# A change to a kernel

A Trainium2 kernel in raw Bass. Each change is traced through the code before it is run; then its result is given, and at the end why.

## The inputs

From the reference program:

~~~python
D_MODEL = 1024
BATCH = 1
SEQ = 256
DEPTH = 4
DEC_BATCH = 1
DEC_SEQ = 64
PAST_LEN = 128
CHUNK = 64
N_MIXERS = 3
N_A = (DEPTH + 2) // 3
N_B = (DEPTH + 1) // 3
N_C = DEPTH // 3
NORM_EPS = 1e-6
ROPE_THETA = 500000.0
Q_BLOCK = 128
A_HEADS = 16
A_HEAD_DIM = 64
A_KV_HEADS = 2
A_ROT = A_HEAD_DIM // 4
IDX_HEADS = 8
IDX_DIM = 64
IDX_ROT = IDX_DIM // 4
TOPK_MAX = 256
A_O_Q = A_HEADS * A_HEAD_DIM
A_O_K = A_O_Q + A_KV_HEADS * A_HEAD_DIM
A_O_V = A_O_K + A_KV_HEADS * A_HEAD_DIM
A_O_QI = A_O_V + IDX_HEADS * IDX_DIM
A_O_KI = A_O_QI + IDX_DIM
A_IN = A_O_KI + IDX_HEADS
B_HEAD_DIM = 64
B_HEADS = D_MODEL // B_HEAD_DIM
B_DECAY_LORA = 64
B_ICL_LORA = 64
B_GATE_LORA = 128
B_GN_EPS = 64e-5
C_HEADS = 16
C_NOPE = 64
C_ROPE = 32
C_V = 64
C_Q_RANK = 512
C_KV_RANK = 256
C_IN = C_Q_RANK + C_KV_RANK + C_ROPE
D_FF = 2816
CONV_W = 3
kernel_name = 'hybrid_dsa_rwkv7_mla_convffn_step'
F32 = jnp.float32
~~~

The reference program's inputs, by name, type and shape:

~~~text
x_prompt: float32 [1, 256, 1024]
x_sample: float32 [1, 64, 1024]
cache_a_k: float32 [2, 1, 128, 2, 64]
cache_a_v: float32 [2, 1, 128, 2, 64]
cache_a_idx: float32 [2, 1, 128, 64]
state_b_wkv: float32 [1, 1, 16, 64, 64]
state_b_shift: float32 [1, 1, 1024]
cache_c_latent: float32 [1, 1, 128, 256]
cache_c_rope: float32 [1, 1, 128, 32]
state_ffn_conv: float32 [4, 1, 2, 5632]
n_mix: float32 [4, 1024]
n_ffn: float32 [4, 1024]
n_final: float32 [1024]
a_w_in: float32 [2, 1024, 1864]
a_w_out: float32 [2, 1024, 1024]
b_mu: float32 [1, 6, 1024]
b_w_rkv: float32 [1, 3, 1024, 1024]
b_w0: float32 [1, 1024]
b_w1: float32 [1, 1024, 64]
b_w2: float32 [1, 64, 1024]
b_a0: float32 [1, 1024]
b_a1: float32 [1, 1024, 64]
b_a2: float32 [1, 64, 1024]
b_g1: float32 [1, 1024, 128]
b_g2: float32 [1, 128, 1024]
b_k_k: float32 [1, 1024]
b_k_a: float32 [1, 1024]
b_r_k: float32 [1, 16, 64]
b_ln_w: float32 [1, 1024]
b_ln_b: float32 [1, 1024]
b_w_out: float32 [1, 1024, 1024]
c_w_in: float32 [1, 1024, 800]
c_g_q: float32 [1, 512]
c_g_kv: float32 [1, 256]
c_w_uq: float32 [1, 512, 1536]
c_w_ukv: float32 [1, 256, 2048]
c_w_out: float32 [1, 1024, 1024]
f_w_up: float32 [4, 1024, 5632]
f_w_conv: float32 [4, 3, 5632]
f_b_conv: float32 [4, 5632]
f_w_down: float32 [4, 2816, 1024]
~~~

## The kernel

This version passes the check below. Parts that the changes do not touch are left out, as marked.

~~~python
from contextlib import ExitStack
import numpy as np
import concourse.bass as bass
from concourse import mybir
F32 = mybir.dt.float32
F32R = mybir.dt.float32r
ALU = mybir.AluOpType
ACT = mybir.ActivationFunctionType
AX = mybir.AxisListType
D, KD = 1024, 8
SEQ, DEC, PAST = 256, 64, 128
T = DEC + SEQ
KEYS = PAST + T
DEPTH, DFF = 4, 2816
# ... lines 15 to 18 left out
SLOT = 2304
# ... lines 20 to 22 left out
DECAY = -float(np.exp(np.float32(-0.5)))
# ... lines 24 to 26 left out
VOFF, _n = {}, 0
for _name, _rows in VECS:
    VOFF[_name] = _n
    _n += _rows
NVEC = _n
VGROUPS = -(-NVEC // 128)
# ... lines 33 to 39 stand in the diff
    _n += _w
NCONST = _n
def constants():
    c = np.zeros((128, NCONST), np.float32)
    def put(name, a):
        o, w = COFF[name]
        c[:a.shape[0], o:o + w] = a
    put("ident", np.eye(128))
    put("ones", np.ones((128, 128)))
    h = np.arange(128) // 64
    put("headsum", (h[:, None] == h[None, :]).astype(np.float32))
# ... lines 51 to 87 left out
    in1 = np.arange(256)[None, :] < (((q + 128) // 64 + 1) * 64)[:, None]
    put("valid0", np.where(in0, 0.0, INVALID))
    put("valid1", np.where(in1, 0.0, INVALID))
    put("off0", np.where(in0, 0.0, OFF))
    put("off1", np.where(in1, 0.0, OFF))
    same = h[:, None] == h[None, :]
    r, s = np.arange(128)[:, None], np.arange(128)[None, :]
    sub = (r // 16) == (s // 16)
    put("m_diag", (same & sub & (s < r)).astype(np.float32))
    put("m_off", (same & ~sub & (s < r)).astype(np.float32))
# ... lines 98 to 103 stand in the diff
    put("eps", np.broadcast_to(np.array([EPS, 64e-5, 0.0], np.float32), (128, 3)))
    return c
class Slab:
    def __init__(self, kind, idx, kt, w, loads, chunks):
        self.kind, self.idx, self.kt, self.w, self.loads, self.chunks = kind, idx, kt, w, loads, chunks
        self.layer = None
def vec_rows(ap):
    names = "abcdef"[:len(ap.shape)]
    flat = ap if len(ap.shape) == 1 else ap.rearrange(f"{' '.join(names)} -> ({' '.join(names)})")
# ... lines 113 to 115 left out
def build(nc, i_, o_):
# ... lines 117 to 119 left out
    def cols(w, c0, n, k0=0, kt=None):
        kt = kt or w.shape[0] // 128
# ... lines 122 to 176 left out
    with ExitStack() as ctx:
        base = [-(-nc.sbuf_base // 64) * 64]
        def at(name, shape, dt, offset):
            return nc.alloc_sbuf_tensor_at(name, shape, dt, offset=offset)
        def size(shape):
            b = 4
            for x in shape[1:]:
                b *= x
            return -(-b // 64) * 64
        def sb(name, shape, dt=F32):
# ... lines 187 to 189 left out
        def sem(name):
# ... lines 191 to 193 left out
        V = sb("V", [128, VGROUPS * 128])
        raw_at = base[0]
# ... lines 196 to 198 left out
        x_at = base[0]
# ... lines 200 to 209 left out
        over = base[0]
# ... lines 211 to 219 left out
        def C(name, rows=128):
            o, w = COFF[name]
            return con[0:rows, o:o + w]
# ... lines 223 to 238 left out
        QT = take("QT", [128, 2, 2, T])
# ... lines 240 to 243 left out
        PT = take("PT", [128, 1024])
# ... lines 245 to 250 left out
        KT = take("KT", [128, 2, KEYS])
# ... lines 252 to 261 left out
        WI = take("WI", [128, 3, 8])
# ... lines 263 to 279 left out
        LATH, LATL = (t[:, 4 * T:4 * T + 2 * KEYS].rearrange("p (k n) -> p k n", k=2) for t in (XHf, XLf))
        take = region(over)
        HN = take("HN", [128, KD, T])
        XX = take("XX", [128, KD, T])
        MX = take("MX", [128, KD, T])
        R = take("R", [128, KD, T])
        K = take("K", [128, KD, T])
        VV = take("VV", [128, KD, T])
        LW = take("LW", [128, KD, T])
        A = take("A", [128, KD, T])
        G = take("G", [128, KD, T])
        LT = take("LT", [128, T])
        LTg = at("LTg", [128, T], F32, rms_at)
        Dend = take("Dend", [128, KD, 5])
        onemka = take("onemka", [128, KD])
        sho = take("sho", [128, 16])
        shot = take("shot", [16, 128])
        x_take = region(x_at)
        L1 = x_take("L1", [128, KD, 256])
        L2 = x_take("L2", [128, 2, D])
        SS = [at(f"SS{g}", [128, 4, 128], F32, a_) for g, a_ in enumerate((sq_at, rms_at))]
# ... lines 301 to 312 stand in the diff
            sem, "w_hi w_lo mm_done con_in vec_in x_in cache_in stored".split())
        (vt_ready, v_copied, xt_ready, x_done, sq_done, ssq_done, ms_done, rms_done, xn_done) = map(
            sem, "vt_ready v_copied xt_ready x_done sq_done ssq_done ms_done rms_done xn_done".split())
        (u_evac, c2_done, hist_done, ust_done, ffn_step, silu_done, g_done, ust_turned, ust_copied) = map(
            sem, "u_evac c2_done hist_done ust_done ffn_step silu_done g_done ust_turned ust_copied".split())
        (tile_evac, perm_done, cos_done, rope_done, turned, turned_in, rows_out, dots_done, relu_done, score_done,
         mask_done, mask_copied) = map(sem, ("tile_evac perm_done cos_done rope_done turned turned_in rows_out dots_done "
                                             "relu_done score_done mask_done mask_copied").split())
        (qk_done, max_done, exp_done, rsum_done, prob_done, pt_turned, pt_act, pt_dve, pv_done, oh_done, ol_done) = map(
            sem, "qk_done max_done exp_done rsum_done prob_done pt_turned pt_act pt_dve pv_done oh_done ol_done".split())
        rows_turned = sem("rows_turned")
        (dve_c, act_c, pool_c, pads_set, y_turned, y_copied) = map(
            sem, "dve_c act_c pool_c pads_set y_turned y_copied".split())
# ... lines 326 to 356 left out
        for layer in range(DEPTH):
            GAIN[norm_of[layer, "mix"]] = ("n_mix", layer)
            GAIN[norm_of[layer, "ffn"]] = ("n_ffn", layer)
        GAIN[norm_final] = ("n_final", 0)
        TILES = ((0, 64), (64, 128), (192, 128))
        (mix_done, rkv_evac, lora_in, lora_mid, lora_act, lora_out, lora_evac, shift_set, shift_turned, shift_out) = map(
# ... lines 363 to 386 stand in the diff
            if "d" in e_:
                d_ += 1
                DVE_AT[z_] = d_
# ... lines 390 to 399 stand in the diff
        block = ctx.enter_context(nc.Block())
        @block.sync
        def _(sp):
            sp.dma_start(con[:, :], i_["const"]).then_inc(con_in, 16)
            xs, xp = i_["x_sample"][0], i_["x_prompt"][0]
            sp.dma_start(xin[0:64, 0, :], xs).then_inc(x_in, 16)
            sp.dma_start(xin[:, 1, :], xp[0:128]).then_inc(x_in, 16)
            sp.dma_start(xin[:, 2, :], xp[128:256]).then_inc(x_in, 16)
            def load(n, f=None, i=None):
                s = slabs[n]
                for dst, src in s.loads:
                    sp.dma_start(raw[n % 2][:, 0:s.kt * s.w].rearrange("p (k w) -> p k w", w=s.w)[:, :, dst:dst + src.shape[2]],
                                 src).then_inc(w_raw[n % 2], 16)
# ... lines 413 to 417 left out
            while n < N:
# ... lines 419 to 421 left out
                if s.kind == "up":
                    layer = s.layer
                    w = i_["f_w_up"][layer]
                    with sp.Fori(0, NF // 2) as i:
                        for j in range(2):
                            wait_free(i * 2 + (n + j))
                            dst = raw[(n + j) % 2][:, 0:2048].rearrange("p (k w) -> p k w", w=256)
                            for h in range(2):
                                src = w[:, bass.ds((i * 2 + j) * 128 + h * DFF, 128)].rearrange("(k p) n -> p k n", p=128)
# ... lines 431 to 440 left out
        r_, e_, q_, w_ = 0, 0, 0, 0
# ... lines 442 to 453 left out
        def _(pool):
            chain = Chain(pool, pool_c)
# ... lines 456 to 493 left out
            def ffn(layer):
                F0 = NF * layer
                st = V[:, VOFF["state_ffn_conv"] + layer * 88:VOFF["state_ffn_conv"] + layer * 88 + 88].rearrange(
# ... lines 497 to 518 left out
            def pool_rwkv(layer):
                s0 = first_slab[layer, "mix"]
                pool.wait_ge(mm_done, done_after[s0 + 11])
                for dst, src in ((L1[:, :, 0:64], i_["b_w1"][0].rearrange("(k p) n -> p k n", p=128)),
# ... lines 523 to 525 left out
                    pool.dma_start(dst, src).then_inc(lora_in, 16)
# ... lines 527 to 530 left out
                flat = LW[:, :, :].rearrange("p k n -> p (k n)")
                pool.tensor_scalar(flat, flat, DECAY, None, ALU.mult).then_inc(lw_done, 1)
                pool.wait_ge(lora_evac, 24)
                for g in range(2):
                    ins = pool.memset(SS[g][:, :, :], 0.0)
                chain(ins)
                for g in range(2):
                    for e in range(2):
                        src = i_["state_b_wkv"][0, 0].rearrange("(g q e) i j -> g e i q j", g=2, e=2)[g, e]
# ... lines 540 to 564 stand in the diff
                                    store(dst, stg[64 * e:64 * e + 64, :, 64 * e:64 * e + 64])
                                else:
                                    pool.dma_start(dst, stg[64 * e:64 * e + 64, :, 64 * e:64 * e + 64]).then_inc(state_stored, 16)
            def pool_mla(layer):
                E, Rb, Q = E0[layer], R0[layer], Q0[layer]
                pool.wait_ge(x_done, 8 * xs_of[norm_of[layer, "mix"]] + 8)
                chain(pool.memset(cr[:, :], 0.0))
# ... lines 572 to 593 left out
            for layer in range(DEPTH):
                mixer, inst = layer % 3, layer // 3
                if mixer == 0:
# ... lines 597 to 605 left out
                    for z, (c, n_) in enumerate(TILES):
                        pool.wait_ge(rows_out, ROWS_BEFORE[layer] + z + 1)
                        if z == 0:
                            dst = [o_[q][inst, 0] for q in ("a_k_sample", "a_v_sample", "a_idx_sample")]
                        else:
                            dst = [o_[q][inst, 0, 128 * (z - 1):128 * z] for q in ("a_k_prompt", "a_v_prompt", "a_idx_prompt")]
# ... lines 612 to 643 left out
        def _(pe):
            ident, ones = C("ident"), C("ones")
# ... lines 646 to 650 left out
            def product(out, n, c0, xh, xl, m=128, start=True, stop=True, before=None):
                wh, wl = parts(n)
                kt = slabs[n].kt
# ... lines 654 to 663 left out
            def turn(out, in_):
                n_ = in_.shape[0]
                return pe.transpose(out, in_, ident[0:n_, 0:n_])
# ... lines 667 to 684 left out
            def qk(q, qt, kt_of, kdim):
                if q:
                    pe.wait_ge(max_done, q)
                for e in range(2):
                    Q_, K_ = qt(e), kt_of(e)
# ... lines 690 to 769 left out
            def dsa(layer):
# ... lines 771 to 809 left out
                for h in range(8):
                    if h >= 2:
                        pe.wait_ge(relu_done, 8 * inst + h - 1)
                    r_ = slice(64 * (h % 2), 64 * (h % 2) + 64)
# ... lines 814 to 838 left out
            def pe_rwkv(layer, _):
# ... lines 840 to 851 left out
                for a in range(3):
                    r_ = (slice(0, 64), slice(64, 128), slice(0, 128))[a]
                    c_ = (slice(0, 64), slice(64, 128), slice(128, 256))[a]
                    pe.wait_ge(mix_done, 4 + a)
                    for k in range(KD):
                        last = pe.matmul(psum[4 + a][r_, 0:T], L1[:, k, c_], MX[:, k, :], start=(k == 0), stop=(k == KD - 1))
# ... lines 858 to 865 left out
                def head_sums(src, base_, wait, free):
                    for k in range(KD):
                        wait(k)
                        free(k)
                        pe.matmul(psum[k % 4][:, 0:T], C("headsum"), src[:, k, :], start=True, stop=True).then_inc(hs_done, 1)
# ... lines 871 to 873 left out
                head_sums(XX, 8, lambda k: pe.wait_ge(bonus_in, k + 1), lambda k: k < 4 or pe.wait_ge(bonus_out, k - 3))
                pe.wait_ge(state_in, 64)
                pe.wait_ge(rec_ready, 1)
                for g in range(2):
                    for q in range(4):
                        last = turn(psum[4 * g][:, 128 * q:128 * q + 128], SS[g][:, q, :])
# ... lines 880 to 949 stand in the diff
                pe.wait_ge(y_mean, 8)
                head_sums(MX, 24, lambda k: pe.wait_ge(y_sq, k + 1), lambda k: k < 4 or pe.wait_ge(y_root, k - 3))
                pe.wait_ge(y_root, 8)
                mixer_out(layer, lambda k: XH[:, k, :], lambda k: XL[:, k, :], lambda: pe.wait_ge(y_parts, 8))
            def pe_mla(layer, _):
                s0, jn = first_slab[layer, "mix"], norm_of[layer, "mix"]
# ... lines 956 to 984 left out
                for j in range(2):
# ... lines 986 to 988 left out
                    for st, c in enumerate((0, 128, 192, 320)):
                        e_ = 7 + 12 * j + st
                        pe.wait_ge(tile_evac, E + e_ - 1)
                        b = psum[0 if e_ % 2 == 0 else 2]
                        for k in range(2):
# ... lines 994 to 996 left out
                            last = pe.matmul(b[:, 0:512], LATL[:, k, c:c + 128], vh, start=False, stop=(k == 1))
                        last.then_inc(mm_done, 1)
                    for h in range(8):
                        e_ = 11 + 12 * j + h
# ... lines 1001 to 1055 left out
        def _(act):
# ... lines 1057 to 1178 left out
            def dsa(layer):
# ... lines 1180 to 1183 left out
                def evac(t):
# ... lines 1185 to 1187 left out
                    if t == 2:
                        dst = WIf[:, :]
                    elif t == 4:
                        dst = VTf[:, :]
                    else:
# ... lines 1193 to 1196 left out
                        dst = qraw[:, r % 2, :]
# ... lines 1198 to 1224 left out
            def act_rwkv(layer, _):
# ... lines 1226 to 1234 left out
                for a in range(3):
                    r_ = (slice(0, 64), slice(64, 128), slice(0, 128))[a]
# ... lines 1237 to 1239 left out
                    for m in range(KD):
                        act.wait_ge(lora_out, 8 * a + m + 1)
                        ps = psum[(8 * a + m) % 4][:, 0:T]
                        if a < 2:
                            act.activation((LW, A)[a][:, m, :], ps, ACT.Sigmoid, bias=vcol(("b_w0", "b_a0")[a], m)).then_inc(lora_evac, 1)
                        else:
                            act.copy(G[:, m, :], ps).then_inc(lora_evac, 1)
                act.wait_ge(cc_done, 1)
                act.activation(T1[:, :, :], HN[:, :, :], ACT.Exp)
                act.activation(T2[:, :, :], HN[:, :, :], ACT.Exp, scale=-1.0).then_inc(decay_done, 1)
                act.wait_ge(lwp_done, 1)
                act.activation(LW[:, :, :], LW[:, :, :], ACT.Exp).then_inc(prev_done, 1)
                act.wait_ge(kk_raw, 1)
                act.activation(XX[:, :, :], MX[:, :, :], ACT.Square).then_inc(kk_sq, 1)
                for k in range(KD):
                    act.wait_ge(hs_done, k + 1)
# ... lines 1256 to 1281 stand in the diff
                for k in range(KD):
                    act.wait_ge(y_mean, k + 1)
                    act.activation(MX[:, k, :], R[:, k, :], ACT.Square).then_inc(y_sq, 1)
                for k in range(KD):
                    act.wait_ge(hs_done, 24 + k + 1)
                    act.activation(MX[:, k, :], psum[k % 4][:, 0:T], ACT.Sqrt, bias=C("eps")[:, 1:2], scale=1.0 / 64).then_inc(y_root, 1)
                mixer_out(layer)
            def act_mla(layer, _):
# ... lines 1290 to 1293 left out
                def evac(e_, dst, rows, cols_, b):
                    act.wait_ge(mm_done, done + e_ + 1)
                    act.copy(dst, psum[b][0:rows, 0:cols_]).then_inc(tile_evac, 1)
# ... lines 1297 to 1312 left out
                for j in range(2):
                    split_hi(s0 + 4 + j)
                    for st in range(4):
                        e_ = 7 + 12 * j + st
                        evac(e_, VC[:, st, 512 * j:512 * j + 512], 128, 512, 0 if e_ % 2 == 0 else 2)
                    for h in range(8):
                        e_ = 11 + 12 * j + h
# ... lines 1320 to 1351 left out
        def _(dve):
            chain = Chain(dve, dve_c)
            def split_lo(n, count=None):
                s_ = slabs[n]
                dve.wait_ge(w_hi, n + 1 if count is None else count)
                w_ = s_.kt * s_.w
# ... lines 1358 to 1525 left out
            def over_pairs(name, n_=4):
                m_ = C(name)
                return m_.rearrange("p (o n) -> p o n", o=1).to_broadcast([128, n_, m_.shape[1]])
            def dve_rwkv(layer, _):
# ... lines 1530 to 1566 left out
                    ins = dve.tensor_tensor_scan(HN[:, k, :], C("scan_keep"), LW[:, k, :], 0.0, ALU.mult, ALU.add)
# ... lines 1568 to 1586 left out
                for k in range(KD):
                    dve.wait_ge(hs_done, 8 + k + 1)
                    dve.tensor_tensor(XX[:, k, :], psum[k % 4][:, 0:T], VV[:, k, :], ALU.mult).then_inc(bonus_out, 1)
                dve.wait_ge(decay_done, 1)
                dve.tensor_copy(Dend[:, :, :], T1[:, :, 63:T:64])
                dve.tensor_tensor(A[:, :, :], A[:, :, :], T2[:, :, :], ALU.mult)
                dve.tensor_tensor(K[:, :, :], K[:, :, :], T2[:, :, :], ALU.mult)
                dve.tensor_tensor(R[:, :, :], R[:, :, :], T1[:, :, :], ALU.mult)
                dve.wait_ge(prev_done, 1)
                f_ = [t[:, :, :].rearrange("p k n -> p (k n)") for t in (MX, LW)]
# ... lines 1597 to 1647 stand in the diff
                for k in range(KD):
                    dve.wait_ge(hs_done, 16 + k + 1)
                    dve.scalar_tensor_tensor(out=R[:, k, :], in0=psum[k % 4][:, 0:T], scalar=-1.0 / 64, in1=R[:, k, :],
                                             op0=ALU.mult, op1=ALU.add).then_inc(y_mean, 1)
                dve.wait_ge(y_mean, 8)
                dve.wait_ge(z_staged, 4)
                for k in range(KD):
                    dve.wait_ge(y_root, k + 1)
                    chain(dve.reciprocal(MX[:, k, :], MX[:, k, :]))
                    chain(dve.tensor_tensor(R[:, k, :], R[:, k, :], MX[:, k, :], ALU.mult))
# ... lines 1658 to 1661 left out
                    dve.tensor_tensor(XL[:, k, :], MX[:, k, :], XH[:, k, :].bitcast(F32), ALU.subtract).then_inc(y_parts, 1)
# ... lines 1663 to 1739 left out
    arrays, ins, outs = {}, {}, {}
# ... lines 1741 to 1743 left out
        ins[name] = nc.dram_tensor(f"in_{name}", a.shape, F32, kind="ExternalInput").ap()
    arrays["in_const"] = constants()
    ins["const"] = nc.dram_tensor("in_const", arrays["in_const"].shape, F32, kind="ExternalInput").ap()
    for name, shape in _OUTS:
# ... lines 1748 to 1751 left out
~~~

## The check

Each version is built for the chip and then run in the instruction-level simulator with its race detector on. The run must end, and the outputs must be finite and agree with the reference within bounds. A version can fail by a data race, a semaphore race, a deadlock, NaN or inf, wrong values, a read of memory that it has not written, or a refusal by the build. The simulator fills memory that was never written with NaN and refuses most reads of bytes that still belong to an earlier tile.

## Change 1, to the kernel above

~~~diff
--- before.py
+++ after.py
@@ -33,7 +33,8 @@
 CONSTS = [("ident", 128), ("ones", 128), ("headsum", 128), ("perm_a", 128), ("perm_c", 96), ("place", 96),
           ("place_rot", 96), ("cos_a", T), ("sin_a", T), ("cos_c", T), ("sin_c", T), ("valid0", 128),
           ("valid1", 256), ("off0", 128), ("off1", 256), ("m_diag", 128), ("mt_diag", 128), ("m_off", 128),
-          ("mt_strict", 128), ("mt_incl", 64), ("scan_keep", T), ("zero", 192), ("eps", 3)]
+          ("mt_strict", 128), ("mt_incl", 64), ("diag16", 128), ("diag16_st", 64), ("m_off_st", 64),
+          ("ident64_st", 64), ("ident16_st", 16), ("scan_keep", T), ("zero", 192), ("eps", 3)]
 COFF, _n = {}, 0
 for _name, _w in CONSTS:
     COFF[_name] = (_n, _w)
@@ -98,6 +99,12 @@
     put("mt_diag", (same & sub & (r < s)).astype(np.float32))
     put("mt_strict", (same & (r < s)).astype(np.float32))
     put("mt_incl", ((r % 64) <= np.arange(64)[None, :]).astype(np.float32))
+    st, c64 = (np.arange(128) % 64)[:, None], np.arange(64)[None, :]
+    put("diag16", (same & sub).astype(np.float32))
+    put("diag16_st", ((st // 16) == (c64 // 16)).astype(np.float32))
+    put("m_off_st", (((st // 16) != (c64 // 16)) & (c64 < st)).astype(np.float32))
+    put("ident64_st", (st == c64).astype(np.float32))
+    put("ident16_st", ((st % 16) == np.arange(16)[None, :]).astype(np.float32))
     keep = np.ones((128, T), np.float32)
     keep[:, ::CHUNK] = 0.0
     put("scan_keep", keep)
@@ -301,12 +308,23 @@
         x_take = region(x_at)
         T1 = x_take("T1", [128, KD, T])
         T2 = x_take("T2", [128, KD, T])
-        BDAT = {}
-        slots_ = []
-        for nm, a0, cnt in (("HN", over, 5), ("LW", over + 6 * size([128, KD, T]), 5), ("T1", x_at, 5), ("T2", x_at + size([128, KD, T]), 5)):
-            slots_ += [a0 + 2048 * z for z in range(cnt)]
-        BD = [[at(f"bd{g}_{z}", [128, 4, 128], F32, slots_[g * 10 + z]) for z in range(10)] for g in range(2)]
-        BX = [[at(f"bx{g}_{z}", [128, 4, 128], F32, raw_at + 2048 * (g * 4 + z)) for z in range(4)] for g in range(2)]
+        slots = [a0 + 2048 * z for a0, cnt in ((over, 5), (over + 6 * size([128, KD, T]), 5), (x_at, 5), (x_at + size([128, KD, T]), 5))
+                 for z in range(cnt)] + [raw_at + 2048 * z for z in range(8)]
+        BD_SLOTS = (("A",), ("B",), ("K",), ("V", "DT"), ("MT", "M4T", "QT", "UB"), ("M", "M4"), ("MO",), ("NT",), ("AR",),
+                    ("Q2", "H"), ("VB",), ("M2", "M8", "BT"), ("M2T", "KT"), ("ZB",))
+        ST_SLOTS = (("MOs", "RS"), ("DTs", "XS"), ("QI", "US"), ("QS",), ("VS",), ("ZS",))
+        S16 = ("MS", "MTS", "M2s", "M2Ts", "M4s", "P1", "P2", "P4", "P8")
+        BD, ST = [{}, {}], [{}, {}]
+        for g in range(2):
+            for z, names in enumerate(BD_SLOTS):
+                t_ = at(f"bd{g}_{z}", [128, 4, 128], F32, slots[14 * g + z])
+                BD[g].update({n_: t_ for n_ in names})
+            a0 = raw_at + (2 + g) * size([128, SLOT])
+            for z, names in enumerate(ST_SLOTS):
+                t_ = at(f"st{g}_{z}", [128, 4, 64], F32, a0 + 1024 * z)
+                ST[g].update({n_: t_ for n_ in names})
+            for z, n_ in enumerate(S16):
+                ST[g][n_] = at(f"s16{g}_{n_}", [128, 4, 16], F32, a0 + 1024 * len(ST_SLOTS) + 256 * z)
         psum = [ctx.enter_context(nc.psum_tensor(f"bank{b}", [128, 512], F32)) for b in range(8)]
         w_raw = [sem("w_raw0"), sem("w_raw1")]
         (w_hi, w_lo, mm_done, con_in, vec_in, x_in, cache_in, stored) = map(
@@ -363,24 +381,37 @@
             sem, "mix_done rkv_evac lora_in lora_mid lora_act lora_out lora_evac shift_set shift_turned shift_out".split())
         (lw_done, cc_done, decay_done, lwp_done, prev_done, kk_raw, kk_sq, hs_done, hs_root, bonus_in, bonus_out, rec_ready) = map(
             sem, "lw_done cc_done decay_done lwp_done prev_done kk_raw kk_sq hs_done hs_root bonus_in bonus_out rec_ready".split())
-        (built_pool, built_dve, state_in, state_turned, state_set, z_turned, z_staged, rec_done, y_mean, y_sq, y_root, y_parts) = map(
-            sem, "built_pool built_dve state_in state_turned state_set z_turned z_staged rec_done y_mean y_sq y_root y_parts".split())
+        (built_pool, state_in, state_turned, state_set, z_turned, z_staged, rec_done, y_mean, y_sq, y_root, y_parts) = map(
+            sem, "built_pool state_in state_turned state_set z_turned z_staged rec_done y_mean y_sq y_root y_parts".split())
         state_stored = sem("state_stored")
         (placed, cqn_done, lat_parts, mla_turned, mla_cached, kc_rope, latf_done) = map(
             sem, "placed cqn_done lat_parts mla_turned mla_cached kc_rope latf_done".split())
         stage_pe = [sem("stage_pe0"), sem("stage_pe1")]
         stage_act = [sem("stage_act0"), sem("stage_act1")]
         stage_dve = [sem("stage_dve0"), sem("stage_dve1")]
-        STAGES = [("mT", "d", ()), ("m", "d", ()), ("nT", "d", ()), ("arT", "d", ()),
-                  ("vt", "a", (0,)), ("bt", "a", (1,)), ("kt", "a", (2,)),
-                  ("m2", "a", (0, 1, 3)), ("m2T", "a", (0, 1, 4)), ("p2", "d", (7, 0, 5)),
-                  ("m4", "a", (7, 8, 6)), ("m4T", "a", (7, 8)), ("p4", "d", (10, 9, 8)),
-                  ("m8", "a", (10, 11, 9)), ("p8", "d", (13, 12, 10)), ("qT", "ad", (14, 1, 11)),
-                  ("q", "a", (14, 1, 12)), ("q2", "a", (15, 16, 13)), ("h", "d", (17, 15, 14)),
-                  ("rhs", "a", (4, 2, 15)), ("x1", "a", (19, 14, 16)), ("u", "a", (20, 18, 17)),
-                  ("y", "a", (21, 3, 18)), ("z", "d", (21, 6, 5, 19))]
+        STAGES = [("mT", "d", (), (("B", "@a"),)), ("m", "d", (), (("A", "@b"),)),
+                  ("ms", "a", ("mT",), (("MT", "%ident16_st"),)), ("mTs", "ad", ("m",), (("M", "%ident16_st"),)),
+                  ("nT", "d", (), (("K", "@a"),)),
+                  ("m2", "ad", ("mT", "ms"), (("MT", "MS"),)), ("m2T", "ad", ("m", "mTs"), (("M", "MTS"),)),
+                  ("arT", "d", (), ()),
+                  ("p2", "d", ("m2", "mTs"), (("M2", "P1"),)),
+                  ("m4", "ad", ("m2", "m2T"), (("M2T", "M2s"),)), ("m4T", "d", ("m2", "m2T"), (("M2", "M2Ts"),)),
+                  ("vt", "a", (), ()),
+                  ("p4", "d", ("m4", "p2"), (("M4", "P2"),)), ("m8", "d", ("m4", "m4T"), (("M4T", "M4s"),)),
+                  ("vs", "a", (), (("V", "%ident64_st"),)),
+                  ("p8", "d", ("m8", "p4"), (("M8", "P4"),)),
+                  ("bt", "a", (), ()), ("qT", "ad", ("p8", "m"), (("MO", "DTs"),)),
+                  ("q", "a", ("p8", "m"), (("DT", "MOs"),)), ("kt", "a", (), ()),
+                  ("q2", "a", ("qT", "q"), (("QT", "QS"),)),
+                  ("rhs", "a", ("nT", "vs"), (("A", "ZS"), ("NT", "VS"))),
+                  ("h", "d", ("q2", "qT"), (("Q2", "QI"),)),
+                  ("x1", "a", ("rhs", "p8"), (("DT", "RS"),)), ("u", "a", ("x1", "h"), (("H", "XS"),)),
+                  ("y", "a", ("u", "arT", "vt"), ()), ("z", "d", ("u", "bt", "kt"), (("BT", "US"), ("KT", "VS")))]
+        AT = {st[0]: z_ for z_, st in enumerate(STAGES)}
+        SIDE = 16
+        WIDTH = {st[0]: 16 if st[0] in ("ms", "mTs", "m2", "m2T", "p2", "m4", "m4T", "p4", "m8", "p8") else 64 for st in STAGES}
         ACT_AT, DVE_AT, a_, d_ = {}, {}, 0, 0
-        for z_, (_, e_, _) in enumerate(STAGES):
+        for z_, (_, e_, _, _) in enumerate(STAGES):
             if "a" in e_:
                 a_ += 1
                 ACT_AT[z_] = a_
@@ -390,10 +421,13 @@
         ACT_STAGES, DVE_STAGES = a_, d_
         CHUNKS = 5
         def taken(eng, g, c, z):
+            z = AT[z] if isinstance(z, str) else z
             if z in ACT_AT:
                 eng.wait_ge(stage_act[g], c * ACT_STAGES + ACT_AT[z])
             if z in DVE_AT:
                 eng.wait_ge(stage_dve[g], c * DVE_STAGES + DVE_AT[z])
+        def pieces(t):
+            return [(t[64 * e:64 * e + 64, :, 64 * e:64 * e + 64], slice(64 * e, 64 * e + 64)) for e in range(2)]
         vec_loads = [0]
         STORES_AT = {}
         n_cache = 4 * 2
@@ -540,25 +574,29 @@
                         pool.dma_start(SS[g][64 * e:64 * e + 64, :, 64 * e:64 * e + 64], src).then_inc(state_in, 16)
                 pool.wait_ge(rec_ready, 1)
                 for g in range(2):
-                    for z in range(4):
-                        ins = pool.memset(BD[g][z][:, :, :], 0.0)
+                    for name in ("A", "B", "K", "V", "MT", "H"):
+                        ins = pool.memset(BD[g][name][:, :, :], 0.0)
                 ins.then_inc(built_pool, 1)
                 pool.wait_ge(built_pool, 1)
                 for c in range(CHUNKS):
                     for g in range(2):
+                        for name, src, last in (("K", K, "kt"), ("B", A, "bt"), ("A", MX, "rhs")):
+                            if c:
+                                taken(pool, g, c - 1, last)
+                            for dst, r_ in pieces(BD[g][name]):
+                                ins = pool.tensor_copy(dst, src[r_, 4 * g:4 * g + 4, 64 * c:64 * c + 64])
+                        ins.then_inc(built_pool, 1)
+                    for g in range(2):
                         if c:
-                            taken(pool, g, c - 1, 19)
-                            taken(pool, g, c - 1, 20)
-                        for z, src in ((0, MX), (3, VV)):
-                            for e in range(2):
-                                r_ = slice(64 * e, 64 * e + 64)
-                                ins = pool.tensor_copy(BD[g][z][r_, :, r_], src[r_, 4 * g:4 * g + 4, 64 * c:64 * c + 64])
+                            taken(pool, g, c - 1, "x1")
+                        for dst, r_ in pieces(BD[g]["V"]):
+                            ins = pool.tensor_copy(dst, VV[r_, 4 * g:4 * g + 4, 64 * c:64 * c + 64])
                         ins.then_inc(built_pool, 1)
                     if c in (0, CHUNKS - 1):
                         for g in range(2):
                             pool.wait_ge(z_staged, 2 * (c > 0) + g + 1)
                             name = "b_wkv_prompt" if c else "b_wkv_sample"
-                            stg = (BD[0][4 + g] if c else SS[g])
+                            stg = (BD[0][("MT", "M")[g]] if c else SS[g])
                             for e in range(2):
                                 dst = o_[name][0, 0].rearrange("(g q e) i j -> g e i q j", g=2, e=2)[g, e]
                                 if c:
@@ -880,70 +918,62 @@
                     last.then_inc(state_turned, 1)
                 def recurrence(c):
                     cols_ = slice(64 * c, 64 * c + 64)
-                    for z, (name, _, needs) in enumerate(STAGES):
+                    for z, (name, _, needs, terms) in enumerate(STAGES):
                         for g in range(2):
-                            b = BD[g]
-                            vt, bt, kt, Z = BX[g]
+                            b, s_ = BD[g], ST[g]
                             bank = psum[4 * g + z % 4]
                             if z == 0:
-                                pe.wait_ge(built_pool, 2 * c + g + 2)
-                                pe.wait_ge(built_dve, 2 * c + g + 1)
+                                pe.wait_ge(built_pool, 4 * c + g + 2)
                                 if c == 0:
                                     pe.wait_ge(state_set, g + 1)
                                 if c == 1:
                                     pe.wait_ge(z_staged, g + 1)
-                            if z < 4 and c:
-                                taken(pe, g, c - 1, 20 + z)
+                            if name == "vt":
+                                pe.wait_ge(built_pool, 4 * c + g + 4)
+                            if z >= 4:
+                                taken(pe, g, c, z - 4)
+                            elif c:
+                                taken(pe, g, c - 1, max(w for w in range(len(STAGES)) if w % 4 == z))
                             if name == "rhs":
                                 pe.wait_ge(state_set, 2 * (c > 0) + g + 1)
                                 if c:
-                                    taken(pe, g, c - 1, 23)
+                                    taken(pe, g, c - 1, "z")
                             for q_ in needs:
                                 taken(pe, g, c, q_)
-                            def mm(lhs, rhs, n_=128, start=True, stop=True, o=0):
-                                for q in range(4):
-                                    r = rhs(q) if callable(rhs) else rhs[:, q, :]
-                                    x = pe.matmul(bank[:, o + n_ * q:o + n_ * q + n_], lhs[:, q, :], r, start=start, stop=stop,
-                                                  skip_group_check=True)
-                                return x
-                            if name == "arT":
-                                mm(b[1], lambda q: R[:, 4 * g + q, cols_], 64)
-                                last = mm(b[2], lambda q: R[:, 4 * g + q, cols_], 64, o=256)
-                            elif name in ("vt", "bt", "kt"):
-                                src = b[{"vt": 3, "bt": 1, "kt": 2}[name]]
-                                for q in range(4):
-                                    last = turn(bank[:, 128 * q:128 * q + 128], src[:, q, :])
-                            elif name in ("rhs", "z", "y"):
-                                for q in range(4):
-                                    if name == "rhs":
-                                        terms = ((b[0][:, q, :], Z[:, q, :]), (b[7][:, q, :], vt[:, q, :]))
-                                    elif name == "z":
-                                        terms = ((bt[:, q, :], b[1][:, q, :]), (kt[:, q, :], vt[:, q, :]))
+                            n_ = WIDTH[name]
+                            for q in range(4):
+                                if name == "arT":
+                                    for w, l_ in enumerate("BK"):
+                                        last = pe.matmul(bank[:, 256 * w + 64 * q:256 * w + 64 * q + 64], b[l_][:, q, :],
+                                                         R[:, 4 * g + q, cols_], start=True, stop=True, skip_group_check=True)
+                                elif name in ("vt", "bt", "kt"):
+                                    last = turn(bank[:, 128 * q:128 * q + 128], b[name[0].upper()][:, q, :])
+                                else:
+                                    if name == "y":
+                                        ar = b["AR"][:, :, :].rearrange("p a (b n) -> p (a b) n", n=64)
+                                        ops = ((b["ZB"][:, q, :], R[:, 4 * g + q, cols_]), (b["UB"][:, q, :], ar[:, q, :]),
+                                               (b["VB"][:, q, :], ar[:, 4 + q, :]))
                                     else:
-                                        ar = b[8][:, :, :].rearrange("p a (b n) -> p (a b) n", n=64)
-                                        terms = ((Z[:, q, :], R[:, 4 * g + q, cols_]), (b[1][:, q, :], ar[:, q, :]),
-                                                 (vt[:, q, :], ar[:, 4 + q, :]))
-                                    n_ = 64 if name == "y" else 128
-                                    for w, (l_, r_) in enumerate(terms):
+                                        ops = [(b[l_][:, q, :], C(r_[1:]) if r_[0] == "%" else
+                                                {"@a": MX, "@b": A}[r_][:, 4 * g + q, cols_] if r_[0] == "@" else s_[r_][:, q, :])
+                                               for l_, r_ in terms]
+                                    for w, (l_, r_) in enumerate(ops):
                                         last = pe.matmul(bank[:, n_ * q:n_ * q + n_], l_, r_, start=(w == 0),
-                                                         stop=(w == len(terms) - 1), skip_group_check=True)
-                            else:
-                                l_, r_ = {"mT": (1, 0), "m": (0, 1), "nT": (2, 0), "m2": (4, 5), "m2T": (5, 4), "p2": (1, 9),
-                                          "m4": (2, 1), "m4T": (1, 2), "p4": (5, 3), "m8": (4, 5), "p8": (1, 9), "qT": (6, 3),
-                                          "q": (3, 6), "q2": (4, 5), "h": (1, 2), "x1": (3, 4), "u": (9, 5)}[name]
-                                last = mm(b[l_], b[r_])
+                                                         stop=(w == len(ops) - 1), skip_group_check=True)
                             last.then_inc(stage_pe[g], 1)
                 for c in range(CHUNKS):
                     recurrence(c)
                     if c in (0, CHUNKS - 1):
                         for g in range(2):
-                            taken(pe, g, c, 23)
-                            taken(pe, g, c, 20)
+                            taken(pe, g, c, "z")
+                            for w in range(len(STAGES) - 4, len(STAGES)):
+                                if w % 4 == 0:
+                                    taken(pe, g, c, w)
                             for q in range(4):
-                                last = turn(psum[4 * g][:, 128 * q:128 * q + 128], BX[g][3][:, q, :])
+                                last = turn(psum[4 * g][:, 128 * q:128 * q + 128], BD[g]["ZB"][:, q, :])
                             last.then_inc(z_turned, 1)
                 for g in range(2):
-                    for z in (20, 21, 22, 23):
+                    for z in range(len(STAGES) - 4, len(STAGES)):
                         taken(pe, g, CHUNKS - 1, z)
                 pe.wait_ge(z_staged, 4)
                 head_sums(R, 16, lambda k: None, lambda k: k < 4 or pe.wait_ge(y_mean, k - 3))
@@ -1256,26 +1286,38 @@
                     act.activation(XX[:, k, :], psum[k % 4][:, 0:T], ACT.Sqrt).then_inc(hs_root, 1)
                 for g in range(2):
                     act.wait_ge(state_turned, g + 1)
-                    act.copy(BX[g][3][:, :, :], psum[4 * g][:, :].rearrange("p (q n) -> p q n", q=4)).then_inc(state_set, 1)
+                    bank = psum[4 * g][:, :].rearrange("p (q n) -> p q n", q=4)
+                    act.copy(BD[g]["ZB"][:, :, :], bank)
+                    for e in range(2):
+                        r_ = slice(64 * e, 64 * e + 64)
+                        ins = act.copy(ST[g]["ZS"][r_, :, :], bank[r_, :, r_])
+                    ins.then_inc(state_set, 1)
                 for c in range(CHUNKS):
-                    for z, (name, e_, _) in enumerate(STAGES):
+                    for z, (name, e_, _, _) in enumerate(STAGES):
                         if "a" not in e_:
                             continue
                         for g in range(2):
                             act.wait_ge(stage_pe[g], len(STAGES) * c + z + 1)
-                            bank = psum[4 * g + z % 4]
-                            dst = {"vt": BX[g][0], "bt": BX[g][1], "kt": BX[g][2], "m2": BD[g][1], "m2T": BD[g][2], "m4": BD[g][5],
-                                   "m4T": BD[g][4], "m8": BD[g][1], "qT": BD[g][4], "q": BD[g][5], "q2": BD[g][1],
-                                   "rhs": BD[g][4], "x1": BD[g][5], "u": BD[g][1]}.get(name)
+                            n_ = 128 if name in ("vt", "bt", "kt") else WIDTH[name]
+                            bank = psum[4 * g + z % 4][:, 0:4 * n_].rearrange("p (q n) -> p q n", q=4)
+                            full = {"vt": "VB", "bt": "BT", "kt": "KT"}
+                            stacked = {"ms": "MS", "mTs": "MTS", "m2": "M2s", "m2T": "M2Ts", "m4": "M4s", "vs": "VS", "q": "QS",
+                                       "rhs": "RS", "x1": "XS", "u": "US"}
+                            diag = {"qT": "QT", "q2": "Q2", "u": "UB"}
                             if name == "y":
-                                act.copy(R[:, 4 * g:4 * g + 4, 64 * c:64 * c + 64],
-                                         bank[:, 0:256].rearrange("p (q n) -> p q n", q=4)).then_inc(stage_act[g], 1)
-                            else:
-                                act.copy(dst[:, :, :], bank[:, :].rearrange("p (q n) -> p q n", q=4)).then_inc(stage_act[g], 1)
+                                ins = act.copy(R[:, 4 * g:4 * g + 4, 64 * c:64 * c + 64], bank)
+                            if name in full:
+                                ins = act.copy(BD[g][full[name]][:, :, :], bank)
+                            if name in stacked:
+                                ins = act.copy(ST[g][stacked[name]][:, :, :], bank)
+                            if name in diag:
+                                for dst, r_ in pieces(BD[g][diag[name]]):
+                                    ins = act.copy(dst, bank[r_, :, :])
+                            ins.then_inc(stage_act[g], 1)
                     if c in (0, CHUNKS - 1):
                         for g in range(2):
                             act.wait_ge(z_turned, 2 * (c > 0) + g + 1)
-                            act.copy((BD[0][4 + g] if c else SS[g])[:, :, :], psum[4 * g][:, :].rearrange("p (q n) -> p q n", q=4)
+                            act.copy((BD[0][("MT", "M")[g]] if c else SS[g])[:, :, :], psum[4 * g][:, :].rearrange("p (q n) -> p q n", q=4)
                                      ).then_inc(z_staged, 1)
                 split_hi(first_slab[layer, "out"])
                 act.wait_ge(state_stored, 64)
@@ -1597,51 +1639,64 @@
                 dve.scalar_tensor_tensor(out=f_[0], in0=f_[0], scalar=-1.0, in1=f_[1], op0=ALU.mult, op1=ALU.mult).then_inc(rec_ready, 1)
                 dve.wait_ge(rec_ready, 1)
                 dve.wait_ge(built_pool, 1)
+                def spread(dst, bank, mask, n_):
+                    w_ = dst.shape[2]
+                    shape = [128, 4, w_ // n_, n_]
+                    m_ = C(mask).rearrange("p (u o n) -> p u o n", u=1, n=n_).to_broadcast(shape)
+                    return dve.tensor_tensor(dst[:, :, :].rearrange("p q (o n) -> p q o n", n=n_),
+                                             bank.rearrange("p q (o n) -> p q o n", o=1).to_broadcast(shape), m_, ALU.mult)
                 for c in range(CHUNKS):
-                    for g in range(2):
-                        if c:
-                            taken(dve, g, c - 1, 22)
-                            taken(dve, g, c - 1, 23)
-                        for z, src in ((1, A), (2, K)):
-                            for e in range(2):
-                                r_ = slice(64 * e, 64 * e + 64)
-                                ins = dve.tensor_copy(BD[g][z][r_, :, r_], src[r_, 4 * g:4 * g + 4, 64 * c:64 * c + 64])
-                        ins.then_inc(built_dve, 1)
-                    for z, (name, e_, _) in enumerate(STAGES):
+                    for z, (name, e_, _, _) in enumerate(STAGES):
                         if "d" not in e_:
                             continue
                         for g in range(2):
                             dve.wait_ge(stage_pe[g], len(STAGES) * c + z + 1)
-                            b = BD[g]
-                            bank = psum[4 * g + z % 4][:, :].rearrange("p (q n) -> p q n", q=4)
+                            b, s_ = BD[g], ST[g]
+                            n_ = WIDTH[name]
+                            bank = psum[4 * g + z % 4][:, 0:4 * n_].rearrange("p (q n) -> p q n", q=4)
+                            if "a" in e_:
+                                dve.wait_ge(stage_act[g], c * ACT_STAGES + ACT_AT[z])
                             if name == "mT":
-                                chain(dve.tensor_tensor(b[4][:, :, :], bank, over_pairs("mt_diag"), ALU.mult))
-                                ins = dve.tensor_tensor(b[9][:, :, :], b[4][:, :, :], over_pairs("ident"), ALU.add)
+                                ins = spread(b["MT"], bank, "mt_diag", 64)
                             elif name == "m":
-                                dve.tensor_tensor(b[5][:, :, :], bank, over_pairs("m_diag"), ALU.mult)
-                                ins = dve.tensor_tensor(b[6][:, :, :], bank, over_pairs("m_off"), ALU.mult)
+                                spread(b["M"], bank, "m_diag", 64)
+                                spread(b["MO"], bank, "m_off", 64)
+                                ins = dve.tensor_tensor(s_["MOs"][:, :, :], bank, over_pairs("m_off_st"), ALU.mult)
                             elif name == "nT":
-                                ins = dve.tensor_tensor(b[7][:, :, :], bank, over_pairs("mt_strict"), ALU.mult)
+                                ins = spread(b["NT"], bank, "mt_strict", 64)
                             elif name == "arT":
-                                ins = dve.tensor_tensor(b[8][:, :, :].rearrange("p a (b n) -> p (a b) n", n=64),
+                                ins = dve.tensor_tensor(b["AR"][:, :, :].rearrange("p a (b n) -> p (a b) n", n=64),
                                                         psum[4 * g + z % 4][:, :].rearrange("p (q n) -> p q n", q=8),
                                                         over_pairs("mt_incl", 8), ALU.mult)
-                            elif name in ("p2", "p4", "p8", "h"):
-                                old, new = {"p2": (9, 3), "p4": (3, 9), "p8": (9, 3), "h": (2, 9)}[name]
-                                ins = dve.tensor_tensor(b[new][:, :, :], bank, b[old][:, :, :], ALU.add)
+                            elif name == "mTs":
+                                ins = dve.tensor_tensor(s_["P1"][:, :, :], s_["MTS"][:, :, :], over_pairs("ident16_st"), ALU.add)
+                            elif name in ("m2", "m2T", "m4", "m4T", "m8"):
+                                src = s_[name.upper() + "s"][:, :, :] if "a" in e_ else bank
+                                ins = spread(b[name.upper()], src, "diag16", 16)
+                            elif name in ("p2", "p4"):
+                                old = {"p2": "P1", "p4": "P2"}[name]
+                                ins = dve.tensor_tensor(s_[name.upper()][:, :, :], bank, s_[old][:, :, :], ALU.add)
+                            elif name == "p8":
+                                chain(dve.tensor_tensor(s_["P8"][:, :, :], bank, s_["P4"][:, :, :], ALU.add))
+                                spread(s_["DTs"], s_["P8"][:, :, :], "diag16_st", 16)
+                                ins = spread(b["DT"], s_["P8"][:, :, :], "diag16", 16)
                             elif name == "qT":
-                                dve.wait_ge(stage_act[g], c * ACT_STAGES + ACT_AT[z])
-                                ins = dve.tensor_tensor(b[2][:, :, :], b[4][:, :, :], over_pairs("ident"), ALU.add)
+                                ins = dve.tensor_tensor(s_["QI"][:, :, :], bank, over_pairs("ident64_st"), ALU.add)
+                            elif name == "h":
+                                for dst, r_ in pieces(b["H"]):
+                                    ins = dve.tensor_tensor(dst, bank[r_, :, :], s_["QI"][r_, :, :], ALU.add)
                             else:
-                                Z = BX[g][3]
-                                chain(dve.tensor_tensor(Z[:, :, :], bank, Z[:, :, :], ALU.add))
-                                for q in range(4):
-                                    ins = dve.tensor_scalar(Z[:, q, :], Z[:, q, :], Dend[:, 4 * g + q, c:c + 1], None, ALU.mult)
+                                chain(dve.tensor_tensor(s_["ZS"][:, :, :], bank, s_["ZS"][:, :, :], ALU.add))
+                                end = Dend[:, 4 * g:4 * g + 4, c:c + 1]
+                                chain(dve.tensor_tensor(s_["ZS"][:, :, :], s_["ZS"][:, :, :], end.to_broadcast([128, 4, 64]), ALU.mult))
+                                for dst, r_ in pieces(b["ZB"]):
+                                    ins = dve.tensor_copy(dst, s_["ZS"][r_, :, :])
                             ins.then_inc(stage_dve[g], 1)
                     if c == 0:
                         for g in range(2):
                             dve.wait_ge(z_turned, g + 1)
-                            dve.memset(BX[g][3][:, :, :], 0.0).then_inc(state_set, 1)
+                            dve.memset(ST[g]["ZS"][:, :, :], 0.0)
+                            dve.memset(BD[g]["ZB"][:, :, :], 0.0).then_inc(state_set, 1)
                 dve.wait_ge(z_turned, 4)
                 dve.sem_inc(rec_done, 1)
                 split_lo(first_slab[layer, "out"])
~~~

### Trace

1. Hunks in order.
 - CONSTS: five added masks, 128+64+64+64+16 = 336 columns, 1344 bytes per partition.
 - constants(): their contents.
 - Allocation: `BX` goes. 14 `BD` slots of 2048 bytes per g, 6 `ST` slots of 1024, 9 of 256, several names per slot.
 - Semaphores and `STAGES`: `built_dve` goes; 27 stages with terms, `WIDTH`, and `taken` by name.
 - Pool: memset of six tiles, copies of K, B, A, then V; final staging in `MT`/`M`.
 - PE: `recurrence`, bank `4*g + z%4`, new moving operands and waits.
 - ACT: state copy, stage copies.
 - DVE: `spread`, the P chain, `H`, `ZS`/`ZB`.

2. Space. One [128,8,320] tile is 10240 bytes, exactly five slots, so HN, LW, T1 and T2 give 20. Eight more in raw end at 16384, below 2*9216 = 18432. An ST group takes 6144+2304 = 8448, below 9216, at raw_at+18432 and +27648. The allocations there (lines 196 to 198) are left out; the split weight buffers are the evident owners. The SBUF total cannot be formed; growth is 1344 bytes.

3. Do earlier contents still live? `H` of g=1 is slot 23, in raw. Pool memsets it after `rec_ready`, which DVE increments after its reads of LW, T1, T2. A raw load during the recurrence was already impossible, since `BX` covered the same 16384 bytes. ST is first written by ACT after `state_turned`, so earlier PE products are complete. ACT's later `split_hi` follows its wait for the last `z_turned`, which PE increments after taking stage z. Closed on the printed lines.

4. Indices: mT0 m1 ms2 mTs3 nT4 m2 5 m2T6 arT7 p2 8 m4 9 m4T10 vt11 p4 12 m8 13 vs14 p8 15 bt16 qT17 q18 kt19 q2 20 rhs21 h22 x1 23 u24 y25 z26. Banks: z>=4 waits for z-4. At c=1, z=0..3 wait for 24, 25, 26, 23, the last stages on those banks. The state transpose goes to bank 4g and waits for 24 and z. A PSUM conflict on "ad" stages? DVE waits for `stage_act` first, and `taken` waits for both. No overlap remains.

5. `built_pool`: 1 after the memsets, then four per chunk. At c=0, K/B/A give 2 and 3, V gives 4 and 5; PE waits for `4*c+g+2` = 2, 3 and `4*c+g+4` = 4, 5. At c=2 they are 10, 11 and 12, 13; at c=4, 18, 19 and 20, 21. All match.

6. Pool now reads A and K, written by DVE. Is there an edge? Those writes precede the operation that increments `rec_ready`, and the Trainium skill's PSUM page states that VectorE's queue is strict FIFO. PE's direct reads of MX and A also follow `pe.wait_ge(rec_ready, 1)`. MX is overwritten only after `y_mean`, hence after every stage and pool copy.

7. Reuse by pool. K's last reader is kt 19, B's bt 16, A's rhs 21; V shares with DT, last read by x1 23. Exactly those are waited for. DT is written at 15, after PE read V at 11 and 14.

8. Aliases within a chunk.
 - MT is read at 2 and 5, M4T written at 10 and read at 13, QT written at 17 and read at 20, UB written at 24 and read at 25.
 - M is read at 3 and 6, M4 written at 9. M2 is read at 8 and 10, M8 written at 13 and read at 15, BT written at 16.
 - M2T is read at 9, KT written at 19. Q2 is read at 22, H written after that PE stage.
 - MOs is read at 18, RS written at 21. DTs is read at 17, XS written at 23. QI is read by PE and DVE at 22; US is written at 24, and PE u needs h.
 Each writer waits for a later `stage_pe` count, so none overtakes a reader.

9. Are off-diagonal blocks zero where only pieces are written? QT and UB follow masked full writes of MT and M4T. DT is written in full; V, A, B, K and H start from memset. ZB begins as the transpose of a zero-padded SS and is cleared at c=0. No unwritten half is read.

10. Algebra. B^T times MX[:,.,64] gives stacked per-head mT, because BD B separates heads on the contraction; m and nT likewise. MT^T times `ident16_st` picks M[t,j] of the 16-block, hence MS. MT^T MS = M², M2T^T M2s = M⁴, M2^T P1 + P1 is the old P2. M4^T P2 and M8^T P4 continue it. MO^T DTs and DT^T MOs match the old (6,3) and (3,6). QT^T QS and Q2^T QI + QI match the old q2 and h.

11. The rest: rhs = A^T ZS + NT^T VS; x1 = DT^T RS; u = H^T XS; z = BT^T US + KT^T VS. VS is V^T in stacked form. Full `UB`, `VB` and `ZB` serve y. These equal the old products.

12. DVE reading its own results. P1 is read at p2, where PE needs mTs; P2 and P4 similarly. QI is read at h, where PE needs qT. P8 and ZS have `chain` between dependent operations. From one z to the next, PE rhs waits for z of c-1. The DVE page's warning about same-engine reads is met by these waits.

13. State counts: ACT brings `state_set` to 1, 2; DVE's memsets bring 3, 4; PE asks 1, 2 at c=0 and 3, 4 after. The ZS memset is before the incrementing ZB memset in the same queue. `z_turned` and `z_staged` reach 4, matching the final waits. At c=1 PE waits for `z_staged`, which ACT raises right after chunk 0; no cycle.

14. Shapes. `spread` with n=64 uses [128,4,2,64], with n=16 [128,4,8,16], and for DTs [128,4,4,16]: three free dimensions, at most one PSUM input. PE outputs cover all 128 partitions and 4*n columns. Each group closes before the next q's `start`, so the bit clearing of a bank, as the Trainium skill's PSUM page states it, destroys no open sum. Pool touches only SBUF.

15. Final staging. At c=4 ACT writes BD[0] `MT` and `M` after `z_turned`; PE has read UB and M4 by then. Pool stores after `z_staged` 3 and 4, diagonal blocks only.

16. No fault was found. The riskiest access is the reuse of weight buffers by ST; `act.wait_ge(state_turned, g + 1)` and the later `z_turned` waits close it. What remains open is the unseen SBUF total and left-out allocation lines. The forecast is a pass.

Verdict before the run: it passes the check (chance of passing: 84 in 100).

### Result

The version passed the check.

## Why change 1 passed

A near version failed with a data race:

~~~text
PsumBankConflict: PSUM bank conflict (core 0): Activation READ(bank3) and the earlier DVE READ(bank3) both use PSUM bank 3, partitions 0-31, and nothing orders them: the earlier instruction is DVE instruction #643 and engine Activation is only synchronized with DVE instructions through #639.
Prior Instruction I-13943 : DVE TensorTensor wait:S[stage_pe0]>=4 out=[dt.float32@s160_P1_158_set:[[64, 128], [1, 64]]] in=[dt.float32@bank3_set:[[512, 128], [1, 64]], dt.float32@con_50_set+3744:[[4275, 128], [0, 4], [1, 16]]] op=AluOpType.add  update:S[stage_dve0]++1
[cut]
~~~

From that version to this one (the hunks that bear on the fault; 3 others are left out):

~~~diff
--- before.py
+++ after.py
@@ -1655,4 +1655,6 @@
                             n_ = WIDTH[name]
                             bank = psum[4 * g + z % 4][:, 0:4 * n_].rearrange("p (q n) -> p q n", q=4)
+                            if "a" in e_:
+                                dve.wait_ge(stage_act[g], c * ACT_STAGES + ACT_AT[z])
                             if name == "mT":
                                 ins = spread(b["MT"], bank, "mt_diag", 64)
@@ -1668,7 +1670,8 @@
                                                         over_pairs("mt_incl", 8), ALU.mult)
                             elif name == "mTs":
-                                ins = dve.tensor_tensor(s_["P1"][:, :, :], bank, over_pairs("ident16_st"), ALU.add)
+                                ins = dve.tensor_tensor(s_["P1"][:, :, :], s_["MTS"][:, :, :], over_pairs("ident16_st"), ALU.add)
                             elif name in ("m2", "m2T", "m4", "m4T", "m8"):
-                                ins = spread(b[name.upper()], bank, "diag16", 16)
+                                src = s_[name.upper() + "s"][:, :, :] if "a" in e_ else bank
+                                ins = spread(b[name.upper()], src, "diag16", 16)
                             elif name in ("p2", "p4"):
                                 old = {"p2": "P1", "p4": "P2"}[name]
~~~

The easiest break was a stage marked `"ad"`, where ACT and DVE both wait for the same PE increment and both want its bank. In the near version the DVE instruction for `mTs` waited only for `S[stage_pe0]>=4` and read bank 3, and ACT's copy for that stage read bank 3 too. The message names this pair: two reads of bank 3, partitions 0-31, with nothing between them. The deciding rule is in the message and in the Trainium skill's PSUM page: two engines on one bank and quadrant must be ordered, reads against reads included.

Here `if "a" in e_:` puts `dve.wait_ge(stage_act[g], c * ACT_STAGES + ACT_AT[z])` before every DVE branch. For `mTs` at c=0 that is a wait for 2, which ACT's own `mTs` copy supplies. DVE then forms `P1` from `s_["MTS"]` in SBUF, and `src = s_[name.upper() + "s"][:, :, :] if "a" in e_ else bank` does the same for `m2`, `m2T` and `m4`. `qT` still reads PSUM, but after the wait. From stage 4 on PE reuses a bank only after `taken(pe, g, c, z - 4)`, and in the first four stages of a later chunk only after `taken` on that bank's last stage of the chunk before; for an `"ad"` stage `taken` waits for both engines.

The skill page has such reads raise an error and mostly return wrong data on the chip; the near version was not run there.

The trace in hindsight. Step 4 decided it: its question on `"ad"` stages is the near version's conflict, closed by the `stage_act` wait. Step 14 has one false count: "4*n columns". With `WIDTH` 64 that gives 256, but `arT`, `vt`, `bt` and `kt` each write 512 columns; this stays within one bank and changes nothing. The other recounted figures hold: 336 columns, 8448 bytes, stage indices 0 to 26, `built_pool` up to 21. Steps 2 and 3 rested on left-out allocation lines, step 2 calling the weight buffers the "evident owners". The result settles that the build accepted the space and that the simulator saw no clash there; it does not show which tiles lie under ST.

To carry over. When a change lets two engines evacuate the same PSUM stage, check that one waits for the other's completion before touching that bank, even if both only read; a shared wait on the matmul orders neither against the other.
